# A change to a kernel

A Trainium2 kernel in raw Bass. Each change is traced through the code before it is run; then its result is given, and at the end why.

## The inputs

From the reference program:

~~~python
D_MODEL = 1024
BATCH = 1
SEQ = 1024
DEPTH = 2
DEC_BATCH = 8
DEC_SEQ = 4
PAST_LEN = 2048
PAGE_SIZE = 128
D_MIX = D_MODEL
D_A = D_MIX // 2
HEAD_A = 64
N_HEADS_A = D_A // HEAD_A
LORA_W = 64
LORA_A = 64
LORA_G = 128
D_A_PROJ = 3 * D_A + LORA_W + LORA_A + LORA_G
SPLITS_A = (D_A, 2 * D_A, 3 * D_A, 3 * D_A + LORA_W, 3 * D_A + LORA_W + LORA_A)
D_B = D_MIX - D_A
S5_GROUP = 16
N_GROUPS_B = D_B // S5_GROUP
S5_STATE = 64
D_IN_AB = D_A_PROJ + D_B
HEAD_C = 128
HALF_C = HEAD_C // 2
N_HEADS_C = D_MIX // HEAD_C
SCALE_C = HALF_C ** -0.5
Q_BLOCK = 128
D_FF = 4 * D_MODEL
RMS_EPS = 1e-6
GN_EPS = 64e-5
DECAY_SCALE = math.exp(-0.5)
LAMBDA_INIT = 0.8 - 0.6 * math.exp(-0.3 * 1)
NEG_INF = -1e30
F32 = jnp.float32
kernel_name = 'hybrid_rwkv7_s5_diffattn_decoder_step'
~~~

The reference program's inputs, by name, type and shape:

~~~text
x_prompt: float32 [1, 1024, 1024]
x_sample: float32 [8, 4, 1024]
state_shift: float32 [8, 1792]
state_wkv: float32 [8, 8, 64, 64]
state_ssm_re: float32 [8, 32, 64]
state_ssm_im: float32 [8, 32, 64]
cache_k: float32 [160, 128, 8, 128]
cache_v: float32 [160, 128, 8, 128]
page_table: int32 [8, 16]
c_prompt: float32 [1, 1024]
c_sample: float32 [8, 1024]
norm_mix: float32 [2, 1024]
norm_mlp: float32 [2, 1024]
norm_f: float32 [1024]
w_ada: float32 [2, 1024, 6144]
b_ada: float32 [2, 6144]
w_out: float32 [2, 1024, 1024]
w_up: float32 [2, 1024, 4096]
w_down: float32 [2, 4096, 1024]
w_in_ab: float32 [1024, 2304]
rwkv_mu: float32 [1792]
rwkv_w0: float32 [512]
rwkv_w_up: float32 [64, 512]
rwkv_a0: float32 [512]
rwkv_a_up: float32 [64, 512]
rwkv_g_up: float32 [128, 512]
rwkv_k_k: float32 [512]
rwkv_k_a: float32 [512]
rwkv_r_k: float32 [8, 64]
rwkv_lnx_w: float32 [512]
rwkv_lnx_b: float32 [512]
s5_lam_re: float32 [32, 64]
s5_lam_im: float32 [32, 64]
s5_log_dt: float32 [32]
s5_b_re: float32 [32, 64, 16]
s5_b_im: float32 [32, 64, 16]
s5_c_re: float32 [32, 16, 64]
s5_c_im: float32 [32, 16, 64]
s5_d: float32 [32, 16]
s5_w_glu: float32 [512, 512]
s5_b_glu: float32 [512]
diff_w_qkv: float32 [1024, 3072]
diff_lq1: float32 [64]
diff_lk1: float32 [64]
diff_lq2: float32 [64]
diff_lk2: float32 [64]
diff_subln: float32 [128]
~~~

## The kernel

This version passes the check below. Parts that the changes do not touch are left out, as marked.

~~~python
import math
from contextlib import ExitStack
import numpy as np
import concourse.bass as bass
from concourse import mybir
F32 = mybir.dt.float32
I32 = mybir.dt.int32
ALU = mybir.AluOpType
ACT = mybir.ActivationFunctionType
AX = mybir.AxisListType
P = 128
D = 1024
KT = D // P
TP, NB, TS = 1024, 8, 4
NS = NB * TS
T = TP + NS
CH = T // 3
CHUNKS = [(i * CH, (i + 1) * CH) for i in range(3)]
TILES = [(i * P, P) for i in range(TP // P)] + [(TP, NS)]
N_PAIR = 4
ZT = 14
C64 = 64
N_G, G_CH, S_ST = 32, 16, 64
L8 = 8
NC8 = TP // L8
H_C, PAGE, N_PAGES, N_POOL = 8, 128, 16, 160
EPS, GN_EPS = 1e-6, 64e-5
DECAY = math.exp(-0.5)
LAM0 = 0.8 - 0.6 * math.exp(-0.3)
NEG = -1e30
TWO_PI_HI = 6.28125
TWO_PI_LO = 2 * math.pi - TWO_PI_HI
ROUND = 1.5 * 2.0 ** 23
PI_IN = 3.1415925
VEC = {}
# ... lines 36 to 39 left out
N_VEC = sum(n for _, n in VEC.values())
SH_M, SC_M, G_M, SH_F, SC_F, G_F = range(0, 48, 8)
AT_ADA, AT_IN = 0, 48
AT_PAIRS = AT_IN + 1
AT_U = AT_PAIRS + 2 * N_PAIR
AT_GLU = AT_U + 2
AT_OUT = [AT_GLU + 1, None]
AT_MLP = [AT_OUT[0] + 4, None]
AT_QKV = AT_MLP[0] + 32
AT_OUT[1] = AT_QKV + 12
AT_MLP[1] = AT_OUT[1] + 4
N_ITEMS = AT_MLP[1] + 32
def weight_stream(w):
    def dense(src, k0, c0, n):
        return [[(src[k0:k0 + 1024, :], c0 + i * 256, 256)] for i in range(n)]
    def mlp(layer):
        return [x for q in range(4)
                for x in dense(w["w_up"][layer], 0, q * 1024, 4) + dense(w["w_down"][layer], q * 1024, 0, 4)]
# ... lines 58 to 64 left out
    items += dense(w["diff_w_qkv"], 0, 0, 12)
    items += dense(w["w_out"][1], 0, 0, 4) + mlp(1)
    assert len(items) == N_ITEMS
    return items
KIND = {step: kind for kind, steps in {
    "start": "step masks consts cond_sig silu vecs_turned cond_turned condT lam_dots lam_exps xin_turned xin_copied "
             "mod_copied mod_turned mod_biased zb_zero",
    "norm": "squares squares_used std h_ready",
    "tile": "set_done set_free relu x_mid x_part x_ready hidden mixed weights_used zb_ready zb_used",
    "mix_in": "lora_ready sg_ready lw_sig a_ready g_ready kk_sq rk_prod lx e_lx e_l e_nl kk_norm gn_std s0_turned s0_copied "
              "sfin_turned sout_ready gn_sq mix_ready",
    "chunk": "tm_turned tm_ready grams gram_masked d2 d2_copied d4 d4_copied d8 d8_copied f4p f_level level_p1 "
             "level_copied level_p2 akkv m_ready rhs_ready xy xy_copied zq zq_copied tt tt_ready rw_free o_sample "
# ... lines 78 to 88 left out
class Ledger:
    def __init__(self, nc, ctx, known):
        self.nc, self.ctx, self.known = nc, ctx, known
        self.sems, self.count, self.at = {}, {}, {}
    def sem(self, name):
        if name not in self.sems:
            self.sems[name] = self.ctx.enter_context(self.nc.semaphore(name))
        return self.sems[name]
    def sig(self, engine, *steps, by=1):
        name = f"{engine}_{KIND.get(steps[0][0], steps[0][0])}"
        self.count[name] = self.count.get(name, 0) + by
        for step in steps:
            self.at[step] = (name, self.count[name])
        return self.sem(name), by
    def when(self, *step):
        if self.known is None:
            return self.sem("first_build"), 1
        name, value = self.known[step]
        return self.sem(name), value
    def own(self, engine, step):
        name = f"{engine}_{KIND.get(step[0], step[0])}"
        return self.sem(name), self.count[name]
class Region:
    def __init__(self, buf, size):
        self.buf, self.size, self.at = buf, size, 0
    def take(self, *shape, parts=P):
        n = int(np.prod(shape))
        assert self.at + n <= self.size, (self.at, n, self.size)
        ap = self.buf[0:parts, self.at:self.at + n]
        self.at += n
        if len(shape) == 1:
            return ap
        names = " ".join(f"d{i}" for i in range(len(shape)))
        return ap.rearrange(f"p ({names}) -> p {names}", **{f"d{i}": s for i, s in enumerate(shape)})
def mid(ap, n):
    return ap.unsqueeze(1).to_broadcast([ap.shape[0], n, ap.shape[1]])
def rep(ap, n):
    return ap.unsqueeze(len(ap.shape)).to_broadcast(list(ap.shape) + [n])
def smp(ap):
    return ap[:, TP:T].rearrange("p (b q) -> p b q", q=TS)
# ... lines 129 to 132 left out
GROUPS = [(g, [(2 * g * P, P), (2 * g * P + P, P)], P) for g in range(4)] + [(4, [(TP, NS)], NS)]
class Memory:
    def __init__(self, nc, ctx):
        def sb(name, shape, dt=F32):
            return ctx.enter_context(nc.sbuf_tensor(name, shape, dt))
        def tiles(buf):
            return buf[:, 0:KT * T].rearrange("p (k t) -> p k t", t=T)
        self.xbuf, self.hbuf, self.mbuf = (sb(n, [P, KT * T]) for n in ("xbuf", "hbuf", "mbuf"))
        self.xT, self.hT, self.mT = tiles(self.xbuf), tiles(self.hbuf), tiles(self.mbuf)
        self.ring = sb("ring", [P, 4, 2048])
        WORK = 15900
        work = self.work = sb("work", [P, WORK])
# ... lines 145 to 149 left out
        self.modT = sb("modT", [P, 2, 48, 9])
        self.gain = sb("gain", [P, 2, 2, KT, 9])
        self.condT = sb("condT", [P, KT, 9])
# ... lines 153 to 156 left out
        self.banks = ctx.enter_context(nc.psum_tensor("banks", [P, 8, 512], F32))
        self.spill = nc.dram_tensor("x_spill", (P, KT * T), F32, kind="Internal").ap()
        h = self.hbuf
        self.vrows = h[:, 7100:7228]
        self.brows, self.crows, self.csig = h[0:96, 0:P], h[0:9, 1024:2048], h[0:9, 6000:7024]
        self.srows = h[0:8, 2048:2048 + ZT * P]
        self.lrows = h[0:1, 4096:4352]
        self.modrow = h[0:9, 4608:4864]
        self.sq = work[:, 0:2 * T].rearrange("p (i t) -> p i t", i=2)
        self.rstd = work[:, 2 * T:3 * T]
        r = Region(work, WORK)
        self.zb = r.take(1025 + 40)
        chunkwise = Region(work[:, 8:8 + 1024], 1024)
        self.XY, self.ZTt, self.QTt = chunkwise.take(2, 2, 2, C64), chunkwise.take(2, P), chunkwise.take(2, P)
# ... lines 171 to 212 left out
        self.CYr, self.q1, self.q2 = r.take(8, G_CH), r.take(8, G_CH), r.take(8, G_CH)
        self.ETx, self.Tm = r.take(8, P), r.take(8, P)
        self.Yq = self.ETx
        self.Yqs = r.take(4, P, parts=NB)
        r = Region(self.mbuf[:, 4 * T:8 * T], 4 * T)
        self.ETy, self.G1, self.G2, self.q3 = (r.take(8, P) for _ in range(4))
        self.qT, self.kT, self.oT = self.mT, self.xT, self.hT
        r = Region(work, WORK)
        self.V = r.take(9, D)
        self.Pp = r.take(2, 2, D)
        self.PTp = r.take(8, P)
        self.kout = self.Pp.rearrange("p a b d -> p (a b) d")
        self.st = r.take(2, 16)
        self.kTs = r.take(KT, NS)
        self.sq2 = self.Pp.rearrange("p a b d -> p (a b d)")[:, 0:T]
        self.r2 = self.Pp.rearrange("p a b d -> p (a b d)")[:, T:3 * T].rearrange("p (i t) -> p i t", i=2)
        self.qTs, self.nmask, self.csel = r.take(KT, NS), r.take(15, 4), r.take(NS)
        r = Region(self.xbuf, KT * T)
        self.KTp = r.take(2, KT, P)
        self.Ps = r.take(2048 + NS, parts=64)
        self.PTs = r.take(17, NS)
        self.Os = r.take(D, parts=NS)
# ... lines 235 to 241 left out
    def mask(self, i, n=P):
        return self.msk4[:, i, :] if n == NS else self.msk[:, i, :]
    def vec(self, name, i=0):
        r = VEC[name][0] + i
        return self.vecT[:, r:r + 1]
    def slot(self, n):
        return self.ring[:, n % 4, :]
    def wblock(self, n, width=256, at=0):
        return self.slot(n)[:, at:at + 8 * width].rearrange("p (k m) -> p k m", k=8)
    def page(self, n):
        return self.ring[:, (n % 8) // 2, (n % 2) * 1024:(n % 2) * 1024 + 1024]
def decoder_step(nc, a, o, known):
    with ExitStack() as ctx:
        led = Ledger(nc, ctx, known)
        m = Memory(nc, ctx)
        block = ctx.enter_context(nc.Block())
        sync_program(nc, block, led, m, a, o)
        gpsimd_program(nc, block, led, m, a, o)
        tensor_program(nc, block, led, m)
        vector_program(nc, block, led, m)
        scalar_program(nc, block, led, m)
        return led.at
def sync_program(nc, block, led, m, a, o):
    sig, when = led.sig, led.when
    @block.sync
    def _(sp):
        def load(dst, src, step):
            sp.dma_start(dst, src).then_inc(*sig("dma", step, by=16))
# ... lines 270 to 285 left out
        def weights(first, last):
            for n in range(first, last):
                if n >= 4:
                    sp.wait_ge(*when("weights_used", n - 4))
                if n == AT_OUT[1]:
                    sp.wait_ge(*when("pages_done"))
# ... lines 292 to 312 left out
        for b in range(NB):
            for kind, cache in enumerate(("cache_k", "cache_v")):
                for p in range(N_PAGES):
                    n = (b * 2 + kind) * N_PAGES + p
                    if n < 8:
                        sp.wait_ge(*when("weights_used", AT_OUT[1] - 4 + n // 2))
                    else:
                        sp.wait_ge(*when("page_used", n - 8))
# ... lines 321 to 327 left out
def gpsimd_program(nc, block, led, m, a, o):
    sig, when = led.sig, led.when
    @block.gpsimd
    def _(pool):
        def do(ins, *steps):
            steps = steps or (("step",),)
            ins.then_inc(*sig("pool", *steps))
            pool.wait_ge(*led.own("pool", steps[0]))
        def sel(ap, op, base, pattern, cm, fill=0.0):
            do(nc.gpsimd.affine_select(out=ap, in_=ap, compare_op=op, fill=fill, base=base,
                                       pattern=pattern, channel_multiplier=cm))
        def dma(dst, src, step):
            pool.dma_start(dst, src).then_inc(*sig("pooldma", step, by=16))
# ... lines 341 to 347 left out
        def block_diagonal(ap, n):
            blocks = ap.shape[1] // n
            v = ap.rearrange("p (b c) -> p b c", c=n)
            sel(v, ALU.is_ge, 0, [[-n, blocks], [0, n]], 1)
            sel(v, ALU.is_ge, n - 1, [[n, blocks], [0, n]], -1)
# ... lines 353 to 420 left out
            def rows(t):
                return t[0, t0:t0 + n].rearrange("t h d -> t (h d)")
            def srows(t):
                return t.rearrange("b q h d -> (b q) (h d)")
            pool.wait_ge(*when("v_rows", i))
            dma(rows(o["p_v"]) if i < 8 else srows(o["s_v"]), m.V[0:n, i, :], ("out",))
        for i, (t0, n) in enumerate(TILES):
            pool.wait_ge(*when("k_rows", i))
            dst = o["p_k"][0, t0:t0 + n].rearrange("t h d -> t (h d)") if i < 8 else \
                o["s_k"].rearrange("b q h d -> (b q) (h d)")
            pool.dma_start(dst, m.kout[0:n, i % 4, :]).then_inc(*sig(f"kout{i % 4}", ("k_out", i), by=16))
        for i, (t0, n) in enumerate(TILES):
            pool.wait_ge(*when("y_rows", i))
# ... lines 434 to 439 left out
        pool.wait_ge(*when("out"))
        pool.wait_ge(*when("s5_out"))
def tensor_program(nc, block, led, m):
    sig, when = led.sig, led.when
    banks = m.banks
    @block.tensor
    def _(pe):
        def mm(out, lhsT, rhs, start=True, stop=True):
            return nc.tensor.matmul(out, lhsT, rhs, start=start, stop=stop)
        def tr(out, in_):
            k = in_.shape[0]
            return nc.tensor.transpose(out, in_, m.ident[0:k, 0:k])
        n_tile = [0]
        def ptile(lhs, rhs, kts=KT, used=None):
            n = n_tile[0]
            n_tile[0] += 1
            if n >= 2:
                pe.wait_ge(*when("set_free", n - 2))
            for k in range(kts):
                for c, (t0, t1) in enumerate(CHUNKS):
                    last = mm(banks[:, 3 * (n % 2) + c, 0:CH], lhs(k), rhs(k)[:, t0:t1], k == 0, k == kts - 1)
            last.then_inc(*sig("pe", ("set_done", n), *([("weights_used", used)] if used is not None else [])))
        def dense_tiles(n0, items, src):
            for n in range(n0, n0 + items):
                pe.wait_ge(*when("weights_in", n))
                for half in range(2):
                    w = m.wblock(n)[:, :, half * P:half * P + P]
                    ptile(lambda k: w[:, k, :], lambda k: src[:, k, :], used=n if half else None)
# ... lines 468 to 478 left out
        for i, (t0, n) in enumerate(TILES):
            pe.wait_ge(*when("xin", i))
            for half in range(2):
# ... lines 482 to 486 left out
                last.then_inc(*sig("pe", ("xin_turned", i, half)))
        pe.wait_ge(*when("condT"))
        pe.wait_ge(*when("lam_exps"))
        mm(banks[:, 4, 0:2], m.mean1[0:1, :], m.lam[0:1, 2:4])
        for n in range(AT_ADA, AT_IN):
            pe.wait_ge(*when("weights_in", n))
            if n >= 2:
                pe.wait_ge(*when("mod_copied", n - 2))
            for k in range(KT):
                last = mm(banks[0:9, n % 2, 0:256], m.condT[:, k, :], m.wblock(n)[:, k, :], k == 0, k == KT - 1)
            last.then_inc(*sig("pe", ("weights_used", n)))
            pe.wait_ge(*when("mod_copied", n))
            if n >= 1:
                pe.wait_ge(*when("mod_biased", n - 1))
            for h in range(2):
                last = tr(banks[:, 3, h * 16:h * 16 + 9], m.modrow[:, h * P:h * P + P])
            last.then_inc(*sig("pe", ("mod_turned", n)))
        def norm_sums(tag):
            for k in range(KT):
                pe.wait_ge(*when("squares", tag, k))
                for c, (t0, t1) in enumerate(CHUNKS):
                    last = mm(banks[:, c, 0:CH], m.mean1[:, :], m.sq[:, k % 2, t0:t1], k == 0, k == KT - 1)
                last.then_inc(*sig("pe", ("squares_used", tag, k)))
        def free_banks():
            for n in (n_tile[0] - 2, n_tile[0] - 1):
                if n >= 0:
                    pe.wait_ge(*when("set_free", n))
# ... lines 514 to 556 left out
        for half in range(2):
            n = AT_U + half
            pe.wait_ge(*when("weights_in", n))
            for q in range(12):
# ... lines 561 to 567 left out
                for k in range(KT):
                    last = mm(out, m.hT[:, k, cols], m.wblock(n)[:, k, :], k == 0, k == KT - 1)
                last.then_inc(*sig("pe", ("u_done", i), *([("weights_used", n)] if q == 11 else [])))
        pe.wait_ge(*when("s5_in"))
        pe.wait_ge(*when("d_rows"))
# ... lines 573 to 589 left out
        for ft in range(4):
            w = m.slot(AT_GLU).rearrange("p (k c) -> p k c", k=4)
            ptile(lambda k: w[:, k, ft * P:ft * P + P], lambda k: m.yT[:, k, :], kts=4,
                  used=AT_GLU if ft == 3 else None)
        def out_and_mlp(layer):
            pe.wait_ge(*when("mixed", layer))
            dense_tiles(AT_OUT[layer], 4, m.mT if layer == 0 else m.oT)
            free_banks()
            norm_sums((layer, 1))
            pe.wait_ge(*when("h_ready", layer, 1))
            for q in range(4):
                dense_tiles(AT_MLP[layer] + 8 * q, 4, m.hT)
                pe.wait_ge(*when("hidden", layer, q))
                dense_tiles(AT_MLP[layer] + 8 * q + 4, 4, m.mT)
            free_banks()
# ... lines 605 to 608 left out
        for n in range(AT_QKV + 8, AT_QKV + 12):
            pe.wait_ge(*when("weights_in", n))
            for i, (t0, cnt) in enumerate(TILES):
# ... lines 612 to 614 left out
                for k in range(KT):
                    last = mm(banks[0:cnt, 6 + e % 2, 0:256], m.hT[:, k, t0:t0 + cnt], m.wblock(n)[:, k, :],
                              k == 0, k == KT - 1)
                last.then_inc(*sig("pe", ("v_done", e), *([("weights_used", n)] if i == 8 else [])))
        free_banks()
        for i, (t0, cnt) in enumerate(TILES):
# ... lines 621 to 625 left out
                last.then_inc(*sig("pe", ("k_turned", i, half)))
        for half in range(2):
            pe.wait_ge(*when("k_copied", 8, half))
        for e in (34, 35):
            pe.wait_ge(*when("v_copied", e))
        steps = [(h, i) for h in range(H_C) for i in range(8)]
        def scores(s):
            h, i = steps[s]
            if s:
                pe.wait_ge(*when("scores_free", s - 1))
            for c in range(2):
                cs = slice(64 * c, 64 * c + 64)
                for k0 in range(0, (i + 1) * P, 512):
                    k1 = min(k0 + 512, (i + 1) * P)
                    last = mm(banks[:, 2 * c + k0 // 512, 0:k1 - k0], m.qT[cs, h, i * P:i * P + P], m.kT[cs, h, k0:k1])
            last.then_inc(*sig("pe", ("scores", s)))
        def values(s):
            h, i = steps[s]
            pe.wait_ge(*when("probs", s))
            for b0 in range(0, i + 1, 4):
                bank = 4 + b0 // 4
                if s:
                    pe.wait_ge(*when("pt_copied", s - 1))
                for kb in range(b0, min(b0 + 4, i + 1)):
                    last = tr(banks[:, bank, (kb % 4) * P:(kb % 4) * P + P], m.Pp[:, s % 2, 0, kb * P:kb * P + P])
            last.then_inc(*sig("pe", ("pt_turned", s)))
            pe.wait_ge(*when("pt_copied", s))
            if s >= 2:
                pe.wait_ge(*when("o_copied", s - 2))
            for kb in range(i + 1):
                last = mm(banks[:, 6 + s % 2, 0:P], m.V[:, kb, h * P:h * P + P], m.PTp[:, kb, :], kb == 0, kb == i)
            last.then_inc(*sig("pe", ("o_done", s)))
        scores(0)
        for s in range(len(steps)):
            if s + 1 < len(steps):
                scores(s + 1)
            values(s)
        tensor_sample_attention(pe, led, m, mm, tr)
        pe.wait_ge(*when("oT_done"))
        for h in range(H_C):
            pe.wait_ge(*when("o_sq", h))
            ptile(lambda k: m.mean1[:, :], lambda k: m.sq2, kts=1)
        out_and_mlp(1)
# ... lines 669 to 677 left out
def tensor_rwkv_group(pe, led, m, mm, tr, j, g, tl, n):
    sig, when = led.sig, led.when
    banks = m.banks
    nt, sample = len(tl), n == NS
    units = [(t, h) for t in range(nt) for h in range(2)]
    Dd, Dt, FF, FT, PW, TM, XY, KR = m.Dd, m.Dt, m.FF, m.FT, m.PW, m.TM, m.XY, m.KR
    def cell(bank, i, rows=n, cols=n):
        return banks[0:rows, bank, i * P:i * P + cols]
    if g:
# ... lines 687 to 691 left out
    for h in range(2):
        hs = slice(64 * h, 64 * h + 64)
        for t, (t0, _) in enumerate(tl):
            both = KR[hs, :, t0:t0 + n]
            def two(bank):
                return banks[0:n, bank, t * 256:t * 256 + 256].rearrange("p (i t) -> p i t", i=2)[:, :, 0:n]
            mm(two(2 + h), m.Kf[hs, t0:t0 + n], both)
# ... lines 699 to 705 left out
        last = mm(cell(1, i), Dd[0:n, i, 0:n], Dt[0:n, i, 0:n])
# ... lines 707 to 709 left out
        last = mm(cell(7, i), PW[0:n, 0, i, 0:n], FF[0:n, i, 0:n])
# ... lines 711 to 736 left out
        last = mm(banks[0:n, 4, u * C64:u * C64 + C64], m.AKK[0:n, u, 0:n], TM[0:n, t, 2, h * C64:h * C64 + C64])
# ... lines 738 to 741 left out
        last = mm(cell(5, 2 * t + h, n, P), FF[0:n, 2 * t + h, 0:n], m.RHS[0:n, t, h, :, :])
    last.then_inc(*sig("pe", ("xy", j, g)))
    pe.wait_ge(*when("xy_copied", j, g))
    for t in range(nt):
        def both_heads(bank):
            return banks[:, bank, 0:256].rearrange("p (h t) -> p h t", h=2)[:, :, 0:n]
        us = slice(2 * t, 2 * t + 2)
        mm(both_heads(t), XY[0:n, t, 0, :, :], m.ARB[0:n, us, 0:n])
        mm(both_heads(2 + t), TM[0:n, t, 2, :], m.ARK[0:n, us, 0:n], True, False)
        last = mm(both_heads(2 + t), XY[0:n, t, 1, :, :], m.ARB[0:n, us, 0:n], False, True)
# ... lines 752 to 776 left out
        for half in range(2):
# ... lines 778 to 789 left out
    sig, when = led.sig, led.when
    banks = m.banks
# ... lines 792 to 799 left out
        last = tr(banks[:, gg // 2, c0 + 136:c0 + 144], m.UsA[:, g, 0:8, :].rearrange("p j n -> p (j n)"))
# ... lines 801 to 808 left out
        last = tr(banks[:, 6 + gg // 4, (gg % 4) * P:(gg % 4) * P + P], m.ABx[:, gg, :, :].rearrange("p j n -> p (j n)"))
# ... lines 810 to 812 left out
        last = tr(banks[:, 6 + gg // 4, (gg % 4) * P:(gg % 4) * P + P], m.ABy[:, gg, :, :].rearrange("p j n -> p (j n)"))
# ... lines 814 to 819 left out
        last = mm(banks[:, 4 + gg // 2, c0:c0 + 144], m.ETy[:, gg, :], m.UT[:, gg, :])
# ... lines 821 to 830 left out
        last = mm(outs, m.h0[:, 0, :, g], carry, False, True)
# ... lines 832 to 842 left out
    sig, when = led.sig, led.when
    banks = m.banks
    pe.wait_ge(*when("o_copied", 63))
    pe.wait_ge(*when("o_copied", 62))
    def turn_page(b, p):
        n = b * 2 * N_PAGES + p
        e = b * N_PAGES + p
        pe.wait_ge(*when("page_in", n))
        for half in range(2):
            if e:
                pe.wait_ge(*when("page_copied", e - 1, half))
            for q in range(4):
                h = half * 4 + q
                last = tr(banks[:, 4 + half, q * P:q * P + P], m.page(n)[:, h * P:h * P + P])
            last.then_inc(*sig("pe", ("page_turned", e, half), *([("page_used", n)] if half else [])))
# ... lines 858 to 863 left out
        def qh(h):
            return m.qpad[:, b % 2, h * 64:h * 64 + 64]
# ... lines 866 to 905 left out
def vector_program(nc, block, led, m):
    sig, when = led.sig, led.when
    banks, v = m.banks, nc.vector
    vec, mask = m.vec, m.mask
    @block.vector
    def _(ve):
        def do(ins, *steps):
            steps = steps or (("step",),)
            ins.then_inc(*sig("vector", *steps))
            ve.wait_ge(*led.own("vector", steps[0]))
        def tt(out, x, y, op, *steps):
            do(v.tensor_tensor(out, x, y, op), *steps)
        def ts(out, x, s1, o1, s2=None, o2=None, steps=()):
            do(v.tensor_scalar(out, x, s1, None, o1) if o2 is None else v.tensor_scalar(out, x, s1, s2, o1, o2), *steps)
        def stt(out, x, s, y, o1, o2, *steps):
            do(v.scalar_tensor_tensor(out=out, in0=x, scalar=s, in1=y, op0=o1, op1=o2), *steps)
        def cp(out, x, *steps):
            do(v.tensor_copy(out, x), *steps)
        def red(out, x, op, *steps):
            do(v.tensor_reduce(out, x, AX.X, op), *steps)
        n_tile = [0]
        def next_set():
            n = n_tile[0]
            n_tile[0] += 1
            return n, 3 * (n % 2)
        V_ = dict(ve=ve, do=do, tt=tt, ts=ts, stt=stt, cp=cp, red=red)
# ... lines 932 to 946 left out
        for i in range(2):
            q, k = m.lrows[:, 128 * i:128 * i + 64], m.lrows[:, 128 * i + 64:128 * i + 128]
            tt(q, q, k, ALU.mult)
            red(m.lam[0:1, i:i + 1], q, ALU.add, *([("lam_dots",)] if i else []))
        for n in range(48):
            layer, s = n // 24, (n % 24) * 2
            ve.wait_ge(*when("mod_turned", n))
            tt(m.modT[:, layer, s:s + 2, :], banks[:, 3, 0:32].rearrange("p (m b) -> p m b", b=16)[:, :, 0:9],
               rep(m.bT[:, layer * 48 + s:layer * 48 + s + 2], 9), ALU.add, ("mod_biased", n))
        cp(m.lam[:, 4:6], banks[:, 4, 0:2])
        tt(m.lam[:, 6:7], m.lam[:, 4:5], m.lam[:, 5:6], ALU.subtract)
        ts(m.lam[:, 6:7], m.lam[:, 6:7], -float(D), ALU.mult, -LAM0, ALU.add)
        for layer in range(2):
            for w, (sc, nm) in enumerate(((SC_M, "norm_mix"), (SC_F, "norm_mlp"))):
# ... lines 961 to 964 left out
        def norm(layer, w):
            ve.wait_ge(*when("std", (layer, w)))
            do(v.reciprocal(m.rstd, m.rstd))
            for k in range(KT):
                h, x = m.hT[:, k, :], m.xT[:, k, :]
                last = [("h_ready", layer, w)] if k == KT - 1 else []
                if layer == 2:
                    stt(h, x, vec("norm_f", k), m.rstd, ALU.mult, ALU.mult, *last)
                    continue
                G, sh = m.gain[:, layer, w, k, :], m.modT[:, layer, (SH_M, SH_F)[w] + k, :]
                stt(h[:, 0:TP], x[:, 0:TP], G[:, 0:1], m.rstd[:, 0:TP], ALU.mult, ALU.mult)
                ts(h[:, 0:TP], h[:, 0:TP], sh[:, 0:1], ALU.add)
                tt(smp(h), smp(x), smp(m.rstd), ALU.mult)
                tt(smp(h), smp(h), rep(G[:, 1:9], TS), ALU.mult)
                tt(smp(h), smp(h), rep(sh[:, 1:9], TS), ALU.add, *last)
# ... lines 980 to 985 left out
        def shifted(dst, zi, n):
            mu = vec("rwkv_mu", zi)
            z, zp = m.zb[:, 1:1 + TP], m.zb[:, 0:TP]
            s = m.zb[:, 1025:1065].rearrange("p (b q) -> p b q", q=5)
            ve.wait_ge(*when("zb_ready", n))
            tt(dst[:, 0:TP], zp, z, ALU.subtract)
            stt(dst[:, 0:TP], dst[:, 0:TP], mu, z, ALU.mult, ALU.add)
            tt(smp(dst), s[:, :, 0:4], s[:, :, 1:5], ALU.subtract)
            stt(smp(dst), smp(dst), mu, s[:, :, 1:5], ALU.mult, ALU.add, ("zb_used", n))
        shifted(m.lora, 12, next_set()[0])
        shifted(m.sgd, 13, next_set()[0])
        for j in range(N_PAIR):
# ... lines 998 to 1005 left out
            KK = KR[:, 0, :]
# ... lines 1007 to 1033 left out
            def ch(ap):
                return ap[:, 0:TP].rearrange("p (c t) -> p c t", t=C64)
# ... lines 1036 to 1089 left out
        def out_and_mlp(layer):
            ve.wait_ge(*when("x_back", layer))
            residual(layer, G_M, 8, ("x_mid", layer))
            norm(layer, 1)
            for q in range(4):
                for k in range(8):
                    n, s = next_set()
                    ve.wait_ge(*when("relu", n))
                    tt(m.mT[:, k, :], m.mT[:, k, :], m.mT[:, k, :], ALU.mult, *([("hidden", layer, q)] if k == 7 else []))
                residual(layer, G_F, 8, ("x_ready", layer + 1) if q == 3 else ("x_part", layer, q))
        out_and_mlp(0)
        norm(1, 0)
        for _ in range(16):
            next_set()
        for h in range(H_C):
            for i in range(8):
                s = h * 8 + i
                nk = (i + 1) * P
                P0, P1, st = m.Pp[:, s % 2, 0, 0:nk], m.Pp[:, s % 2, 1, 0:nk], m.st[:, s % 2, :]
                ve.wait_ge(*when("scores", s))
                for c in range(2):
                    diag = banks[:, 2 * c + i // 4, (i % 4) * P:(i % 4) * P + P]
                    tt(diag, diag, mask(CAUSAL), ALU.add)
                    row = banks[:, 2 * c:2 * c + 2, :].rearrange("p b k -> p (b k)")[:, 0:nk]
                    red(st[:, c:c + 1], row, ALU.max)
                ts(st[:, 2:4], st[:, 0:2], -1.0, ALU.mult, steps=[("row_max", s)])
                ve.wait_ge(*when("scores_free", s))
                do(v.reciprocal(st[:, 6:8], st[:, 4:6]))
                tt(st[:, 8:9], st[:, 7:8], m.lam[:, 6:7], ALU.mult)
                ts(P0, P0, st[:, 6:7], ALU.mult)
                stt(P0, P1, st[:, 8:9], P0, ALU.mult, ALU.add, ("probs", s))
        vector_sample_attention(nc, led, m, V_)
        ts(m.ss[:, 0:1], vec("diff_subln"), 1.0 - LAM0, ALU.mult)
        for h in range(H_C):
            next_set()
            ve.wait_ge(*when("o_std", h))
            do(v.reciprocal(m.r2[:, h % 2, :], m.r2[:, h % 2, :]))
# ... lines 1127 to 1130 left out
def vector_rwkv_group(nc, led, m, V_, j, g, tl, n):
    when = led.when
    ve, do, tt, ts, stt, cp = (V_[x] for x in ("ve", "do", "tt", "ts", "stt", "cp"))
    banks, mask, ident = m.banks, m.mask, m.ident
# ... lines 1135 to 1139 left out
    for h in range(2):
        def gram(bank, i):
            return banks[0:n, bank, 0:nt * 256].rearrange("p (t i c) -> p t i c", i=2, c=P)[:, :, i, 0:n]
        us = slice(h, k, 2)
# ... lines 1144 to 1151 left out
    F = FF[0:n, 0:k, 0:n]
    ts(F, Dt[0:n, 0:k, 0:n], -1.0, ALU.mult)
    tt(F, F, mid(ident[0:n, 0:n], k), ALU.add, ("gram_masked", j, g))
    def cells(bank):
        return banks[0:n, bank, 0:k * P].rearrange("p (u t) -> p u t", t=P)[:, :, 0:n]
    ve.wait_ge(*when("d2", j, g))
# ... lines 1158 to 1192 left out
    TT, SBD, QO, WC = m.TT, m.SBD, m.QO, m.WC
# ... lines 1194 to 1211 left out
    for half in range(2):
# ... lines 1213 to 1225 left out
def vector_s5(nc, led, m, V_):
    when = led.when
    ve, do, tt, ts, stt, cp = (V_[x] for x in ("ve", "do", "tt", "ts", "stt", "cp"))
    banks, v = m.banks, nc.vector
    A, S, M = ALU.add, ALU.subtract, ALU.mult
# ... lines 1231 to 1256 left out
    def cmul(xr, xi, yr, yi, outr, outi, t1, t2):
        tt(t1, xr, yr, M)
        tt(t2, xi, yi, M)
        tt(t1, t1, t2, S)
        tt(t2, xr, yi, M)
        tt(outi, xi, yr, M)
        tt(outi, outi, t2, A)
        cp(outr, t1)
# ... lines 1265 to 1324 left out
        def power(xo, yo, xi, yi):
            tt(xo, xi, ar, M)
            tt(m.q1, yi, ai, M)
            tt(m.q2, xi, ai, M)
            tt(xo, xo, m.q1, S)
            tt(yo, yi, ar, M)
            tt(yo, yo, m.q2, A)
# ... lines 1332 to 1365 left out
        for half in range(2):
# ... lines 1367 to 1369 left out
        for half in range(2):
# ... lines 1371 to 1373 left out
        for half in range(4):
# ... lines 1375 to 1401 left out
    when = led.when
    ve, do, tt, ts, stt, cp, red = (V_[x] for x in ("ve", "do", "tt", "ts", "stt", "cp", "red"))
    banks, v, ident = m.banks, nc.vector, m.ident
# ... lines 1405 to 1423 left out
    def qpad(b):
        if b >= 2:
            ve.wait_ge(*when("page_scored", (b - 2) * N_PAGES + 15))
        pad = m.qpad[:, b % 2, :].rearrange("p (h s) -> p h s", s=72)
        for c in range(2):
            cs = slice(64 * c, 64 * c + 64)
            cp(pad[cs, :, 4 * c:4 * c + 4], m.qTs[cs, :, b * 4:b * 4 + 4], *([("qpad", b)] if c else []))
# ... lines 1431 to 1467 left out
def scalar_program(nc, block, led, m):
    sig, when = led.sig, led.when
    banks, vec = m.banks, m.vec
    @block.scalar
    def _(ac):
        def do(ins, *steps):
            steps = steps or (("step",),)
            ins.then_inc(*sig("scalar", *steps))
            ac.wait_ge(*led.own("scalar", steps[0]))
        def act(out, x, f, *steps, bias=0.0, scale=1.0, accum=None):
            kw = {"accum_out": accum} if accum is not None else {}
            do(nc.scalar.activation(out, x, f, bias=bias, scale=scale, **kw), *steps)
        def cp(out, x, *steps):
            do(nc.scalar.copy(out, x), *steps)
        n_tile = [0]
        def next_set():
            n = n_tile[0]
            n_tile[0] += 1
            return n, 3 * (n % 2)
# ... lines 1487 to 1490 left out
                ac.wait_ge(*when("xin_turned", i, half))
                cp(m.xT[:, 4 * half:4 * half + 4, t0:t0 + n],
                   banks[:, 6 + half, :].rearrange("p (q t) -> p q t", q=4)[:, :, 0:n], ("xin_copied", i, half),
                   *([("xin_used", i)] + ([("x_ready", 0)] if i == 8 else []) if half else []))
        ac.wait_ge(*when("lam_dots"))
        act(m.lam[0:1, 2:4], m.lam[0:1, 0:2], ACT.Exp, ("lam_exps",))
        for n in range(48):
            ac.wait_ge(*when("weights_used", n))
            if n:
                ac.wait_ge(*when("mod_turned", n - 1))
            cp(m.modrow, banks[0:9, n % 2, 0:256], ("mod_copied", n))
        def squares(layer, w):
            for k in range(KT):
                if k >= 2:
                    ac.wait_ge(*when("squares_used", (layer, w), k - 2))
                act(m.sq[:, k % 2, :], m.xT[:, k, :], ACT.Square, ("squares", (layer, w), k))
            ac.wait_ge(*when("squares_used", (layer, w), KT - 1))
            for c, (t0, t1) in enumerate(CHUNKS):
                act(m.rstd[:, t0:t1], banks[:, c, 0:CH], ACT.Sqrt, *([("std", (layer, w))] if c == 2 else []),
                    bias=m.eps[:, 0:1])
        squares(0, 0)
        def roots(dst, step, **kw):
            n, s = next_set()
            ac.wait_ge(*when("set_done", n))
            for c, (t0, t1) in enumerate(CHUNKS):
                act(dst[:, t0:t1], banks[:, s + c, 0:CH], ACT.Sqrt, *([step, ("set_free", n)] if c == 2 else []), **kw)
        last_z = [None]
        def z_rows(zi):
            n, s = next_set()
            ac.wait_ge(*when("set_done", n))
            if last_z[0] is None:
                ac.wait_ge(*when("zb_zero"))
            else:
                ac.wait_ge(*when("zb_used", last_z[0]))
# ... lines 1525 to 1570 left out
        for i, (bank, cnt) in enumerate(((0, 512), (1, 512), (2, 512), (3, 256))):
# ... lines 1572 to 1627 left out
        def out_and_mlp(layer):
            for _ in range(8):
                next_set()
            ac.wait_ge(*when("x_mid", layer))
            squares(layer, 1)
            for q in range(4):
                for k in range(8):
                    n, s = next_set()
                    ac.wait_ge(*when("set_done", n))
                    for c, (t0, t1) in enumerate(CHUNKS):
                        act(m.mT[:, k, t0:t1], banks[:, s + c, 0:CH], ACT.Relu,
                            *([("relu", n), ("set_free", n)] if c == 2 else []))
                for _ in range(8):
                    next_set()
            ac.wait_ge(*when("x_ready", layer + 1))
# ... lines 1643 to 1649 left out
            for c, (t0, t1) in enumerate(CHUNKS):
                steps = [("set_free", n)] + ([("qk_ready",)] if i == 15 else []) if c == 2 else []
                if i < 8:
                    act(m.qT[:, i, t0:t1], banks[:, s + c, 0:CH], ACT.Copy, *steps, scale=0.125)
                else:
                    cp(m.kT[:, i - 8, t0:t1], banks[:, s + c, 0:CH], *steps)
        cp(m.kTs, m.kT[:, :, TP:T])
        cp(m.qTs, m.qT[:, :, TP:T], ("qs_saved",))
        ac.wait_ge(*when("s5_out"))
        for e in range(36):
            i, t0, cnt = e % 9, *TILES[e % 9]
            c0 = (e // 9) * 256
            ac.wait_ge(*when("v_done", e))
            cp(m.V[0:cnt, i, c0:c0 + 256], banks[0:cnt, 6 + e % 2, 0:256], ("v_copied", e),
               *([("v_rows", i)] if e >= 27 else []))
# ... lines 1665 to 1667 left out
                if i >= 4 and half == 0:
                    ac.wait_ge(*when("k_out", i - 4))
                cp(m.kout[0:cnt, i % 4, half * 512:half * 512 + 512], banks[0:cnt, half, :], ("k_copied", i, half),
                   *([("k_rows", i)] if half else []))
        for i in range(5, 9):
            ac.wait_ge(*when("k_out", i))
        for s in range(64):
            h, i = s // 8, s % 8
            nk = (i + 1) * P
            st = m.st[:, s % 2, :]
            def finish(s):
                h, i = s // 8, s % 8
                ac.wait_ge(*when("pt_turned", s))
                for b0 in range(0, i + 1, 4):
                    b1 = min(b0 + 4, i + 1)
                    cp(m.PTp[:, b0:b1, :], banks[:, 4 + b0 // 4, 0:(b1 - b0) * P].rearrange("p (b q) -> p b q", q=P),
                       *([("pt_copied", s)] if b1 == i + 1 else []))
                ac.wait_ge(*when("o_done", s))
                cp(m.oT[:, h, i * P:i * P + P], banks[:, 6 + s % 2, 0:P], ("o_copied", s))
            ac.wait_ge(*when("row_max", s))
            if s >= 2:
                ac.wait_ge(*when("pt_turned", s - 2))
            for c in range(2):
                row = banks[:, 2 * c:2 * c + 2, :].rearrange("p b k -> p (b k)")[:, 0:nk]
                act(m.Pp[:, s % 2, c, 0:nk], row, ACT.Exp, *([("scores_free", s)] if c else []),
                    bias=st[:, 2 + c:3 + c], accum=st[:, 4 + c:5 + c])
            if s:
                finish(s - 1)
        finish(63)
        scalar_sample_attention(nc, ac, led, m, act, cp)
        ac.wait_ge(*when("oT_done"))
        for h in range(H_C):
            act(m.sq2, m.oT[:, h, :], ACT.Square, ("o_sq", h))
            if h >= 2:
                ac.wait_ge(*when("o_normed", h - 2))
# ... lines 1703 to 1705 left out
        for i, (t0, cnt) in enumerate(TILES):
            for half in range(2):
# ... lines 1708 to 1710 left out
                cp(m.yrow[0:cnt, i % 2, half * 512:half * 512 + 512], banks[0:cnt, 6 + half, :],
                   ("y_row_copied", i, half), *([("y_rows", i)] if half else []))
def scalar_sample_attention(nc, ac, led, m, act, cp):
    when = led.when
    banks = m.banks
    for b in range(NB):
        for p in range(N_PAGES):
            e = b * N_PAGES + p
            ac.wait_ge(*when("page_turned", e, 0))
            if e >= 2:
                ac.wait_ge(*when("page_scored", e - 2))
            cp(m.KTp[:, p % 2, 0:4, :], banks[:, 4, :].rearrange("p (h k) -> p h k", h=4), ("page_copied", e, 0))
        ac.wait_ge(*when("s_max", b))
        ss = m.ss[0:64, :]
        if b:
            ac.wait_ge(*when("pts_done", b - 1))
        act(m.Ps[:, 0:2048], banks[0:64, 0:4, :].rearrange("p b k -> p (b k)"), ACT.Exp, bias=ss[:, 3:4],
            accum=ss[:, 4:5])
        act(m.Ps[:, 2048:2048 + NS], m.Sn, ACT.Exp, ("s_exp", b), bias=ss[:, 3:4], accum=ss[:, 5:6])
_OUTS = [("y_prompt", (1, 1024, 1024)), ("y_sample", (8, 4, 1024)), ("p_shift", (1, 1792)), ("p_wkv", (1, 8, 64, 64)),
# ... lines 1731 to 1733 left out
def kernel(**inputs):
# ... lines 1735 to 1737 left out
    def build(known):
        nc = bacc.Bacc("TRN2", target_bir_lowering=False, num_devices=1)
        a = {k[3:]: nc.dram_tensor(k, v.shape, mybir.dt.from_np(v.dtype), kind="ExternalInput").ap()
             for k, v in arrays.items()}
        o = {n: nc.dram_tensor(f"out_{n}", s, F32, kind="ExternalOutput").ap() for n, s in _OUTS}
        return nc, decoder_step(nc, a, o, known)
# ... lines 1744 to 1748 left out
~~~

## The check

Each version is built for the chip and then run in the instruction-level simulator with its race detector on. The run must end, and the outputs must be finite and agree with the reference within bounds. A version can fail by a data race, a semaphore race, a deadlock, NaN or inf, wrong values, a read of memory that it has not written, or a refusal by the build. The simulator fills memory that was never written with NaN and refuses most reads of bytes that still belong to an earlier tile.

## Change 1, to the kernel above

~~~diff
--- before.py
+++ after.py
@@ -68,7 +68,7 @@
     return items
 KIND = {step: kind for kind, steps in {
     "start": "step masks consts cond_sig silu vecs_turned cond_turned condT lam_dots lam_exps xin_turned xin_copied "
-             "mod_copied mod_turned mod_biased zb_zero",
+             "mod_sums mod_biased zb_zero",
     "norm": "squares squares_used std h_ready",
     "tile": "set_done set_free relu x_mid x_part x_ready hidden mixed weights_used zb_ready zb_used",
     "mix_in": "lora_ready sg_ready lw_sig a_ready g_ready kk_sq rk_prod lx e_lx e_l e_nl kk_norm gn_std s0_turned s0_copied "
@@ -161,7 +161,6 @@
         self.brows, self.crows, self.csig = h[0:96, 0:P], h[0:9, 1024:2048], h[0:9, 6000:7024]
         self.srows = h[0:8, 2048:2048 + ZT * P]
         self.lrows = h[0:1, 4096:4352]
-        self.modrow = h[0:9, 4608:4864]
         self.sq = work[:, 0:2 * T].rearrange("p (i t) -> p i t", i=2)
         self.rstd = work[:, 2 * T:3 * T]
         r = Region(work, WORK)
@@ -216,16 +215,17 @@
         self.Yqs = r.take(4, P, parts=NB)
         r = Region(self.mbuf[:, 4 * T:8 * T], 4 * T)
         self.ETy, self.G1, self.G2, self.q3 = (r.take(8, P) for _ in range(4))
-        self.qT, self.kT, self.oT = self.mT, self.xT, self.hT
+        self.qT, self.kT = self.mT, self.xT
+        self.oT = self.qT
         r = Region(work, WORK)
         self.V = r.take(9, D)
-        self.Pp = r.take(2, 2, D)
         self.PTp = r.take(8, P)
-        self.kout = self.Pp.rearrange("p a b d -> p (a b) d")
-        self.st = r.take(2, 16)
+        self.Pp = self.hbuf[:, 0:6 * D].rearrange("p (a b d) -> p a b d", a=3, b=2)
+        self.kout = self.hbuf[:, 0:4 * D].rearrange("p (a d) -> p a d", a=4)
+        self.st = r.take(3, 16)
         self.kTs = r.take(KT, NS)
-        self.sq2 = self.Pp.rearrange("p a b d -> p (a b d)")[:, 0:T]
-        self.r2 = self.Pp.rearrange("p a b d -> p (a b d)")[:, T:3 * T].rearrange("p (i t) -> p i t", i=2)
+        self.sq2 = self.hbuf[:, 0:T]
+        self.r2 = self.hbuf[:, T:3 * T].rearrange("p (i t) -> p i t", i=2)
         self.qTs, self.nmask, self.csel = r.take(KT, NS), r.take(15, 4), r.take(NS)
         r = Region(self.xbuf, KT * T)
         self.KTp = r.take(2, KT, P)
@@ -491,16 +491,13 @@
         for n in range(AT_ADA, AT_IN):
             pe.wait_ge(*when("weights_in", n))
             if n >= 2:
-                pe.wait_ge(*when("mod_copied", n - 2))
-            for k in range(KT):
-                last = mm(banks[0:9, n % 2, 0:256], m.condT[:, k, :], m.wblock(n)[:, k, :], k == 0, k == KT - 1)
-            last.then_inc(*sig("pe", ("weights_used", n)))
-            pe.wait_ge(*when("mod_copied", n))
-            if n >= 1:
-                pe.wait_ge(*when("mod_biased", n - 1))
-            for h in range(2):
-                last = tr(banks[:, 3, h * 16:h * 16 + 9], m.modrow[:, h * P:h * P + P])
-            last.then_inc(*sig("pe", ("mod_turned", n)))
+                pe.wait_ge(*when("mod_biased", n - 2))
+            for half in range(2):
+                for k in range(KT):
+                    last = mm(banks[:, n % 2, half * 16:half * 16 + 9], m.wblock(n)[:, k, half * P:half * P + P],
+                              m.condT[:, k, :], k == 0, k == KT - 1)
+            last.then_inc(*sig("pe", ("mod_sums", n), ("weights_used", n)))
+        pe.wait_ge(*when("mod_biased", AT_IN - 1))
         def norm_sums(tag):
             for k in range(KT):
                 pe.wait_ge(*when("squares", tag, k))
@@ -593,7 +590,7 @@
                   used=AT_GLU if ft == 3 else None)
         def out_and_mlp(layer):
             pe.wait_ge(*when("mixed", layer))
-            dense_tiles(AT_OUT[layer], 4, m.mT if layer == 0 else m.oT)
+            dense_tiles(AT_OUT[layer], 4, m.mT)
             free_banks()
             norm_sums((layer, 1))
             pe.wait_ge(*when("h_ready", layer, 1))
@@ -629,37 +626,35 @@
         for e in (34, 35):
             pe.wait_ge(*when("v_copied", e))
         steps = [(h, i) for h in range(H_C) for i in range(8)]
-        def scores(s):
-            h, i = steps[s]
-            if s:
-                pe.wait_ge(*when("scores_free", s - 1))
+        for s in range(len(steps) + 2):
             for c in range(2):
-                cs = slice(64 * c, 64 * c + 64)
-                for k0 in range(0, (i + 1) * P, 512):
-                    k1 = min(k0 + 512, (i + 1) * P)
-                    last = mm(banks[:, 2 * c + k0 // 512, 0:k1 - k0], m.qT[cs, h, i * P:i * P + P], m.kT[cs, h, k0:k1])
-            last.then_inc(*sig("pe", ("scores", s)))
-        def values(s):
-            h, i = steps[s]
-            pe.wait_ge(*when("probs", s))
-            for b0 in range(0, i + 1, 4):
-                bank = 4 + b0 // 4
-                if s:
-                    pe.wait_ge(*when("pt_copied", s - 1))
-                for kb in range(b0, min(b0 + 4, i + 1)):
-                    last = tr(banks[:, bank, (kb % 4) * P:(kb % 4) * P + P], m.Pp[:, s % 2, 0, kb * P:kb * P + P])
-            last.then_inc(*sig("pe", ("pt_turned", s)))
-            pe.wait_ge(*when("pt_copied", s))
-            if s >= 2:
-                pe.wait_ge(*when("o_copied", s - 2))
-            for kb in range(i + 1):
-                last = mm(banks[:, 6 + s % 2, 0:P], m.V[:, kb, h * P:h * P + P], m.PTp[:, kb, :], kb == 0, kb == i)
-            last.then_inc(*sig("pe", ("o_done", s)))
-        scores(0)
-        for s in range(len(steps)):
-            if s + 1 < len(steps):
-                scores(s + 1)
-            values(s)
+                if s < len(steps):
+                    h, i = steps[s]
+                    cs = slice(64 * c, 64 * c + 64)
+                    if s:
+                        pe.wait_ge(*when("scores_free", s - 1, c))
+                    for k0 in range(0, (i + 1) * P, 512):
+                        k1 = min(k0 + 512, (i + 1) * P)
+                        last = mm(banks[:, 2 * c + k0 // 512, 0:k1 - k0], m.qT[cs, h, i * P:i * P + P], m.kT[cs, h, k0:k1])
+                    last.then_inc(*sig("pe", ("scores", s, c)))
+                if s < 2:
+                    continue
+                h, i = steps[s - 2]
+                if c == 0:
+                    pe.wait_ge(*when("probs", s - 2))
+                    if s >= 3:
+                        pe.wait_ge(*when("pt_copied", s - 3))
+                    for kb in range(i + 1):
+                        last = tr(banks[:, 4 + kb // 4, (kb % 4) * P:(kb % 4) * P + P],
+                                  m.Pp[:, (s - 2) % 3, 0, kb * P:kb * P + P])
+                    last.then_inc(*sig("pe", ("pt_turned", s - 2)))
+                else:
+                    pe.wait_ge(*when("pt_copied", s - 2))
+                    if s >= 4:
+                        pe.wait_ge(*when("o_copied", s - 4))
+                    for kb in range(i + 1):
+                        last = mm(banks[:, 6 + s % 2, 0:P], m.V[:, kb, h * P:h * P + P], m.PTp[:, kb, :], kb == 0, kb == i)
+                    last.then_inc(*sig("pe", ("o_done", s - 2)))
         tensor_sample_attention(pe, led, m, mm, tr)
         pe.wait_ge(*when("oT_done"))
         for h in range(H_C):
@@ -950,8 +945,8 @@
             red(m.lam[0:1, i:i + 1], q, ALU.add, *([("lam_dots",)] if i else []))
         for n in range(48):
             layer, s = n // 24, (n % 24) * 2
-            ve.wait_ge(*when("mod_turned", n))
-            tt(m.modT[:, layer, s:s + 2, :], banks[:, 3, 0:32].rearrange("p (m b) -> p m b", b=16)[:, :, 0:9],
+            ve.wait_ge(*when("mod_sums", n))
+            tt(m.modT[:, layer, s:s + 2, :], banks[:, n % 2, 0:32].rearrange("p (m b) -> p m b", b=16)[:, :, 0:9],
                rep(m.bT[:, layer * 48 + s:layer * 48 + s + 2], 9), ALU.add, ("mod_biased", n))
         cp(m.lam[:, 4:6], banks[:, 4, 0:2])
         tt(m.lam[:, 6:7], m.lam[:, 4:5], m.lam[:, 5:6], ALU.subtract)
@@ -1101,23 +1096,25 @@
         norm(1, 0)
         for _ in range(16):
             next_set()
-        for h in range(H_C):
-            for i in range(8):
-                s = h * 8 + i
+        for s in range(65):
+            if s < 64:
+                i = s % 8
                 nk = (i + 1) * P
-                P0, P1, st = m.Pp[:, s % 2, 0, 0:nk], m.Pp[:, s % 2, 1, 0:nk], m.st[:, s % 2, :]
-                ve.wait_ge(*when("scores", s))
+                st = m.st[:, s % 3, :]
                 for c in range(2):
+                    ve.wait_ge(*when("scores", s, c))
                     diag = banks[:, 2 * c + i // 4, (i % 4) * P:(i % 4) * P + P]
                     tt(diag, diag, mask(CAUSAL), ALU.add)
                     row = banks[:, 2 * c:2 * c + 2, :].rearrange("p b k -> p (b k)")[:, 0:nk]
-                    red(st[:, c:c + 1], row, ALU.max)
-                ts(st[:, 2:4], st[:, 0:2], -1.0, ALU.mult, steps=[("row_max", s)])
-                ve.wait_ge(*when("scores_free", s))
+                    do(v.tensor_reduce(st[:, 2 + c:3 + c], row, AX.X, ALU.max, negate=True), ("row_max", s, c))
+            if s >= 1:
+                nk = ((s - 1) % 8 + 1) * P
+                P0, P1, st = m.Pp[:, (s - 1) % 3, 0, 0:nk], m.Pp[:, (s - 1) % 3, 1, 0:nk], m.st[:, (s - 1) % 3, :]
+                ve.wait_ge(*when("scores_free", s - 1, 1))
                 do(v.reciprocal(st[:, 6:8], st[:, 4:6]))
                 tt(st[:, 8:9], st[:, 7:8], m.lam[:, 6:7], ALU.mult)
                 ts(P0, P0, st[:, 6:7], ALU.mult)
-                stt(P0, P1, st[:, 8:9], P0, ALU.mult, ALU.add, ("probs", s))
+                stt(P0, P1, st[:, 8:9], P0, ALU.mult, ALU.add, ("probs", s - 1))
         vector_sample_attention(nc, led, m, V_)
         ts(m.ss[:, 0:1], vec("diff_subln"), 1.0 - LAM0, ALU.mult)
         for h in range(H_C):
@@ -1494,11 +1491,6 @@
                    *([("xin_used", i)] + ([("x_ready", 0)] if i == 8 else []) if half else []))
         ac.wait_ge(*when("lam_dots"))
         act(m.lam[0:1, 2:4], m.lam[0:1, 0:2], ACT.Exp, ("lam_exps",))
-        for n in range(48):
-            ac.wait_ge(*when("weights_used", n))
-            if n:
-                ac.wait_ge(*when("mod_turned", n - 1))
-            cp(m.modrow, banks[0:9, n % 2, 0:256], ("mod_copied", n))
         def squares(layer, w):
             for k in range(KT):
                 if k >= 2:
@@ -1653,9 +1645,9 @@
                     act(m.qT[:, i, t0:t1], banks[:, s + c, 0:CH], ACT.Copy, *steps, scale=0.125)
                 else:
                     cp(m.kT[:, i - 8, t0:t1], banks[:, s + c, 0:CH], *steps)
+        ac.wait_ge(*when("s5_out"))
         cp(m.kTs, m.kT[:, :, TP:T])
         cp(m.qTs, m.qT[:, :, TP:T], ("qs_saved",))
-        ac.wait_ge(*when("s5_out"))
         for e in range(36):
             i, t0, cnt = e % 9, *TILES[e % 9]
             c0 = (e // 9) * 256
@@ -1671,29 +1663,29 @@
                    *([("k_rows", i)] if half else []))
         for i in range(5, 9):
             ac.wait_ge(*when("k_out", i))
-        for s in range(64):
-            h, i = s // 8, s % 8
-            nk = (i + 1) * P
-            st = m.st[:, s % 2, :]
-            def finish(s):
-                h, i = s // 8, s % 8
-                ac.wait_ge(*when("pt_turned", s))
-                for b0 in range(0, i + 1, 4):
-                    b1 = min(b0 + 4, i + 1)
-                    cp(m.PTp[:, b0:b1, :], banks[:, 4 + b0 // 4, 0:(b1 - b0) * P].rearrange("p (b q) -> p b q", q=P),
-                       *([("pt_copied", s)] if b1 == i + 1 else []))
-                ac.wait_ge(*when("o_done", s))
-                cp(m.oT[:, h, i * P:i * P + P], banks[:, 6 + s % 2, 0:P], ("o_copied", s))
-            ac.wait_ge(*when("row_max", s))
-            if s >= 2:
-                ac.wait_ge(*when("pt_turned", s - 2))
+        for s in range(66):
             for c in range(2):
-                row = banks[:, 2 * c:2 * c + 2, :].rearrange("p b k -> p (b k)")[:, 0:nk]
-                act(m.Pp[:, s % 2, c, 0:nk], row, ACT.Exp, *([("scores_free", s)] if c else []),
-                    bias=st[:, 2 + c:3 + c], accum=st[:, 4 + c:5 + c])
-            if s:
-                finish(s - 1)
-        finish(63)
+                if s < 64:
+                    nk = (s % 8 + 1) * P
+                    st = m.st[:, s % 3, :]
+                    ac.wait_ge(*when("row_max", s, c))
+                    if s >= 3 and c == 0:
+                        ac.wait_ge(*when("pt_turned", s - 3))
+                    row = banks[:, 2 * c:2 * c + 2, :].rearrange("p b k -> p (b k)")[:, 0:nk]
+                    act(m.Pp[:, s % 3, c, 0:nk], row, ACT.Exp, ("scores_free", s, c),
+                        bias=st[:, 2 + c:3 + c], accum=st[:, 4 + c:5 + c])
+                if s < 2:
+                    continue
+                h, i = (s - 2) // 8, (s - 2) % 8
+                if c == 0:
+                    ac.wait_ge(*when("pt_turned", s - 2))
+                    if s >= 3:
+                        ac.wait_ge(*when("o_done", s - 3))
+                    cp(m.PTp[:, 0:i + 1, :], banks[:, 4:6, :].rearrange("p b (c q) -> p (b c) q", q=P)[:, 0:i + 1, :],
+                       ("pt_copied", s - 2))
+                else:
+                    ac.wait_ge(*when("o_done", s - 2))
+                    cp(m.oT[:, h, i * P:i * P + P], banks[:, 6 + s % 2, 0:P], ("o_copied", s - 2))
         scalar_sample_attention(nc, ac, led, m, act, cp)
         ac.wait_ge(*when("oT_done"))
         for h in range(H_C):
~~~

### Trace

1. The hunks in order.
   - `KIND`: `mod_copied` and `mod_turned` leave "start", `mod_sums` joins.
   - `Memory`: `modrow` goes. `oT` becomes an alias of `qT` (mbuf). `Pp` gets three slots in hbuf[0:6144], `kout` is hbuf[0:4096], `st` gets three slots, and `sq2`/`r2` move to hbuf. `PTp`, `st`, `kTs`, `qTs`, `nmask`, `csel` shift down in work.
   - PE modulation: weights are stationary, output goes to banks 0 and 1 on 128 partitions, no transpose.
   - PE `out_and_mlp`: the source is `m.mT` for both layers.
   - PE attention: two-step-deep pipeline with signals per `c`.
   - Vector: bias from bank n%2; attention with negated max per `c`, probabilities one step late.
   - Scalar: the `modrow` loop goes; the `s5_out` wait moves ahead of `kTs`; attention reordered, one PTp copy over banks 4 and 5.

2. Modulation values. The old code formed a 9x256 row block and turned two 128-column halves. The new matmul takes `m.wblock(n)[:, k, half * P:half * P + P]` (128x128) stationary and `m.condT[:, k, :]` (128x9) moving, which gives 128x9 at columns 0:9 or 16:25. Vector reads `banks[:, n % 2, 0:32]` as (2,16), first 9 columns, so exactly the written ones. Half 1's `start` clears written bits for the whole bank, but half 0 is already complete and the Trainium skill's PSUM page says only bits are cleared, not data. Values match.

3. Modulation order. n=0 uses bank 0, n=1 bank 1, n=2 waits `mod_biased` 0, n=47 waits `mod_biased` 45. Are banks 0 and 1 free at n=0 on all partitions? PE has waited `lam_exps`; scalar issued it after all `xin_copied` and after `lam_dots`, and both helpers wait on each own op, so every earlier PSUM read by scalar, and by vector up to `lam_dots`, is done. After the loop PE waits `mod_biased` 47 before `norm_sums` writes banks 0 to 2. The bank 4 matmul precedes `mod_sums` 47 in PE order, and matmuls complete in order, so `cp(m.lam[:, 4:6], ...)` is covered.

4. Removed scalar loop. It carried waits on `weights_used` and `mod_turned`, which held `squares(0, 0)` back. Now scalar writes `m.sq` (work[0:2112]) right after `lam_exps`. Its input xT was written by scalar itself. k=2 waits `squares_used` 0, so it stalls until PE reaches `norm_sums`. Banks 0 to 2 are read for `rstd` only after `squares_used` 7. Does anyone else use work[0:2112] that early? `zb` overlaps it and is zeroed by a pool step that is left out; it already had to stay clear of the sums that read `sq`. The printed lines show no other user.

5. `kout` in hbuf. The last readers of hT are the V matmuls. Scalar waits `v_done` for e=0..35 before its first `kout` copy, and PE finished the q and k tiles earlier. Before `Pp` is written in the same bytes, scalar waits `k_out` 5 to 8: slots 1, 2, 3, 0, each slot's own semaphore at its last value. Closed.

6. Work layout: V 9216, PTp to 10240, st to 10288, kTs to 10544, qTs to 10800, nmask to 10860, csel to 10892, under 15900. hbuf holds 8448, and 6144 or 3168 fit. `kTs` and `qTs` may now land on S5 output staging; `ac.wait_ge(*when("s5_out"))` now precedes both. `nmask` and `csel` also moved; the lines that write them are left out, so their order against the S5 DMA cannot be read.

7. PE against scalar for scores. At s, c=0 waits `scores_free(s-1, 0)` and writes banks 0, 1; c=1 waits `scores_free(s-1, 1)` and writes banks 2, 3. Scalar's exp for (s-1,c) waited `row_max(s-1,c)`, which follows vector's diagonal write and reduce. So no engine touches a bank pair while another does. Each 512-wide matmul fills one bank.

8. Pp and st slots. s=3, slot 0: scalar waits `pt_turned` 0 before overwriting. That follows `probs(0)`, so vector's reads of P1 are finished as well. `st[:, 2+c]` at s=3 is written by vector after it waited `scores_free(1, 1)` in iteration 2, so scalar's reads for step 0 are past. The accumulators st[4:6] at s=3: `row_max(3,0)` follows `probs(1)` on vector, so the reciprocal of step 0 is over. Middle trip s=30 uses slot 0, last held by 27: the same distances.

9. PTp and banks 4 to 7. PE transposes step s-2 after `pt_copied(s-3)`. Scalar copies after `pt_turned(s-2)` and, for PTp reuse, `o_done(s-3)`. The view `"p b (c q) -> p (b c) q"` has steps 512 and 128 with c=4, so block kb is at bank 4+kb//4, column (kb%4)*128, matching PE. Values go to bank 6+s%2 after `o_copied(s-4)`, which emptied that bank; scalar reads the same one at the same s.

10. Deadlock by hand. s=0: scores c0, c1. s=1: c0 needs `scores_free(0,0)`, which needs `row_max(0,0)`: available. s=2: PE sends scores(2,0), waits `probs(0)`; vector gives it in iteration 1 after `row_max(1,1)`, whose scores PE issued at s=1. PE c=1 waits `pt_copied(0)`; scalar at s=2 first does exp(2,0), needing scores(2,0), already issued, then the copy. s=30: same pattern, `o_done(27)` issued at PE s=29. s=64: `probs(62)` from vector iteration 63. s=65: `probs(63)` from vector iteration 64, which needs `scores_free(63,1)`. Scalar ends with `o_copied(63)`, which `tensor_sample_attention` waits for. No cycle.

11. oT over qT. oT block (h,i) is written after `o_done(s-2)`. The only reader of qT block (h,i) is the scores pair of that same step, earlier in PE order. The sample columns were saved in `qTs` after all q tiles. Could sample scratch sit in mbuf? The printed part (KTp, Ps, PTs, Os) is in xbuf; the rest of `__init__` is left out. Later, oT is squared into `sq2` in hbuf, disjoint now, and `out_and_mlp(1)` reads mT, the same bytes. Relu writes mT only after `x_mid`, behind the output projection.

12. Negated max. `v.tensor_reduce(..., negate=True)` reads PSUM and writes a [P,1] SBUF column, which vector may do. It replaces a max followed by times -1; the Trainium skill does not describe the flag, and a negated result is its plain reading. No printed line waits on an old name such as `("scores", s)` or `("row_max", s)`.

13. Weighing. No printed line leads to a fault. The riskiest new access is oT written over qT, closed by `ac.wait_ge(*when("o_done", s - 2))`; the `kTs` move is closed by the relocated `s5_out` wait. What remains is unseen: the writes of `nmask`/`csel` at their new address against S5 output DMAs, and sample scratch against mbuf. Either would most likely show as a data race. The forecast is a pass.

Verdict before the run: it passes the check (chance of passing: 77 in 100).

### Result

The version passed the check.

## Why change 1 passed

A near version failed with a data race:

~~~text
RaceCondition: Single-core race (core 0)
WRITE(work) without proper synchronization with prior op READ(work) that updates pooldma_s5_out to 16, but this WRITE only waited on pooldma_s5_out >= 0. The prior op is SDMA packets on SWDGE queue 0 (qPoolDynamic) engines 0,1,2,3,4,5,6,7,8,9,10,11,12,13,14,15 (#52 on engine 0).
Prior Instruction I-4400 :  PL DMACopy wait:S[scalar_s5]>=48 out=[dt.float32@out_s_ssm_re_set:[[64, 128], [1, 64]]] in=[dt.float32@work_set+10720:[[15900, 128], [1, 64]]] queue=qPoolDynamic mode=Copy oob_is_err=True cce_op=AluOpType.bypass single_packet=False ant_dge_precooked=False  update:S[pooldma_s5_out]+=16
[cut]
~~~

From that version to this one:

~~~diff
--- before.py
+++ after.py
@@ -1646,7 +1646,7 @@
                 else:
                     cp(m.kT[:, i - 8, t0:t1], banks[:, s + c, 0:CH], *steps)
+        ac.wait_ge(*when("s5_out"))
         cp(m.kTs, m.kT[:, :, TP:T])
         cp(m.qTs, m.qT[:, :, TP:T], ("qs_saved",))
-        ac.wait_ge(*when("s5_out"))
         for e in range(36):
             i, t0, cnt = e % 9, *TILES[e % 9]
~~~

The place most easily broken is the repacking of `work`. With `Pp` gone from that region, `V` ends at 9216, `PTp` at 10240, `st` at 10288, `kTs` at 10544 and `qTs` at 10800. The near version's message shows an S5 output DMA, to `out_s_ssm_re_set`, reading `work_set+10720` for 64 columns, that is 10720 to 10784, inside the new `qTs`. There the two copies stood before `ac.wait_ge(*when("s5_out"))`. The message says the write "only waited on pooldma_s5_out >= 0". It does not name the writing line; likely it is `cp(m.qTs, m.qT[:, :, TP:T], ("qs_saved",))`.

The one moved line puts the wait first, so both copies follow the staged data's departure. In the kernel before the change the late wait was harmless for these bytes: `kTs` and `qTs` lay at 14368 to 14880, and columns 10720 to 10784 belonged to `Pp`/`kout`, first written after the wait.

The deciding rule is in the message and in the Trainium skill's DMA page: waiting for the full completion count on the DMA's semaphore orders other work after it, and a lower count on it does not. Another new reuse, `oT` over `qT`, is held by `ac.wait_ge(*when("o_done", s - 2))`.

The trace in hindsight. The forecast was right. Step 6 decided it: its totals, 10288, 10544 and 10800, recount correctly, and it names the relocated `s5_out` wait. It stopped at "may now land on S5 output staging", since the staging addresses are left out; the message supplies 10720. Step 13 ranks `oT` over `qT` as riskiest, while the near version broke at the copies it named second.

Steps 4, 6 and 11 rested on left-out lines: the other users of work[0:2112], the order of the `nmask` and `csel` writes, and sample scratch in mbuf. Step 12 took the plain reading of `negate=True`. The pass settles these doubts for the simulator only; a chip was not run.

To carry over. When removing a buffer from a packed region shifts later ones down, recompute each shifted range and check that its first writer comes after the wait for any DMA still reading the bytes it now covers.
